# A change to a kernel

A Trainium2 kernel in Tile for eight cores. Each change is traced through the code before it is run; then its result is given, and at the end why.

## The inputs

From the reference program:

~~~python
D_MODEL = 2048
BATCH = 1
SEQ = 1024
DEPTH = 1
CHUNK = 64
Q_BLOCK = 128
N_MIXERS = 4
BRANCH = D_MODEL
EPS = 1e-6
NEG_INF = -1e30
DIFF_V_DIM = 256
DIFF_HEADS = BRANCH // DIFF_V_DIM
DIFF_QK_DIM = DIFF_V_DIM // 2
BAND_HEAD_DIM = 64
BAND_HEADS = BRANCH // BAND_HEAD_DIM
BAND_PAST_CHUNKS = 8
BAND_PAST = BAND_PAST_CHUNKS * CHUNK
BAND_LEN = BAND_PAST + CHUNK
REL_CLIP = 256
FOX_HEAD_DIM = 128
FOX_HEADS = BRANCH // FOX_HEAD_DIM
POOL_WINDOWS = (2, 4, 8, 16)
POOL_GROUP = BRANCH // len(POOL_WINDOWS)
kernel_name = "hybrid_interleaved_streaming_encoder"
_drawn_inputs = setup_float32
def setup_float32(seed: int = 0) -> dict:
    key = jax.random.key(0)
    ks = jax.random.split(key, 24)
    f32 = jnp.float32
    def nrm(k, shape, scale):
        return jax.random.normal(k, shape, f32) * scale
    D, W = D_MODEL, BRANCH
    return {
        "x": nrm(ks[0], (BATCH, SEQ, D), 1.0),
        "c": nrm(ks[1], (BATCH, D), 1.0),
        "ada_w": nrm(ks[2], (DEPTH, D, 3 * D), 0.5 * D ** -0.5),
        "ada_b": nrm(ks[3], (DEPTH, 3 * D), 0.02),
        "norm_pre": 1.0 + nrm(ks[4], (DEPTH, D), 0.05),
        "norm_post": 1.0 + nrm(ks[5], (DEPTH, D), 0.05),
        "diff_w_in": nrm(ks[6], (D, 4 * W), D ** -0.5),
        "diff_w_out": nrm(ks[7], (W, D), W ** -0.5),
        "diff_lambda_q1": nrm(ks[8], (DIFF_QK_DIM,), 0.1),
        "diff_lambda_k1": nrm(ks[9], (DIFF_QK_DIM,), 0.1),
        "diff_lambda_q2": nrm(ks[10], (DIFF_QK_DIM,), 0.1),
        "diff_lambda_k2": nrm(ks[11], (DIFF_QK_DIM,), 0.1),
        "diff_subln": 1.0 + nrm(ks[12], (DIFF_V_DIM,), 0.05),
        "band_w_in": nrm(ks[13], (D, 4 * W), D ** -0.5),
        "band_w_out": nrm(ks[14], (W, D), W ** -0.5),
        "band_rel_bias": nrm(ks[15], (BAND_HEADS, 2 * REL_CLIP + 1), 0.5),
        "fox_w_in": nrm(ks[16], (D, 4 * W + FOX_HEADS), D ** -0.5),
        "fox_w_out": nrm(ks[17], (W, D), W ** -0.5),
        "fox_forget_bias": 2.0 + nrm(ks[18], (FOX_HEADS,), 0.5),
        "pool_w_in": nrm(ks[19], (D, 2 * W), D ** -0.5),
        "pool_w_out": nrm(ks[20], (W, D), W ** -0.5),
        "pool_group_w": nrm(ks[21], (len(POOL_WINDOWS), POOL_GROUP, POOL_GROUP), POOL_GROUP ** -0.5),
        "pool_scale": 1.0 + nrm(ks[22], (W,), 0.1),
    }
def setup_float32(seed=0):
    import zlib
    import numpy as np
    out = dict(_drawn_inputs(seed))
    spreads = {}
    factors = {'norm_pre': 3.249,
     'norm_post': 3.669,
     'diff_lambda_q1': 6.293,
     'diff_lambda_k1': 8.0,
     'diff_lambda_q2': 6.444,
     'diff_lambda_k2': 5.28,
     'diff_subln': 4.149}
    for name, (base, spread) in spreads.items():
        noise = np.random.default_rng([zlib.crc32(name.encode()), seed]).standard_normal(out[name].shape)
        drawn = base * np.exp(spread * noise) if base else spread * noise
        out[name] = __import__('jax').numpy.asarray(drawn.astype(out[name].dtype))
    for name, factor in factors.items():
        out[name] = (out[name] * factor).astype(out[name].dtype)
    return out
def setup_inputs():
    return {k: jnp.asarray(v).astype(jnp.bfloat16) for k, v in setup_float32(0).items()}
~~~

## The kernel

This version passes the check below. Lines that stand in the diff are not repeated here, as marked.

~~~python
from contextlib import ExitStack
import concourse.bass as bass
from concourse import mybir
from concourse.libnrt import PhysicalAddress, get_dma_mask_from_physical, logical_to_physical_core_id
ALL = [list(range(8))]
ACT = mybir.ActivationFunctionType
ALU = mybir.AluOpType
AX = mybir.AxisListType
BF = mybir.dt.bfloat16
F32 = mybir.dt.float32
D = 2048
S = 1024
KT = 16
EPS = 1e-6
LAMBDA_INIT = 0.8 - 0.6
QK_SCALE = 128 ** -0.5
def input_shard_spec():
    eight = ("core_a", "core_b", "hbm")
    return {"c": (None, eight), "ada_w": (None, eight, None)}
def kernel(tc, ins, outs):
    nc = tc.nc
    out = outs[0]
    x = ins["x"][0]
    ada_w = ins["ada_w"][0]
    ada_b = ins["ada_b"]
    w_in = ins["diff_w_in"]
    w_out = ins["diff_w_out"]
    with ExitStack() as ctx:
        const = ctx.enter_context(tc.sbuf_pool(name="const", bufs=1))
        big = ctx.enter_context(tc.sbuf_pool(name="big", bufs=1))
        wk = ctx.enter_context(tc.sbuf_pool(name="wk", bufs=2))
        st = ctx.enter_context(tc.sbuf_pool(name="st", bufs=4))
        early_ctx = ExitStack()
        early = early_ctx.enter_context(tc.sbuf_pool(name="early", bufs=1))
        ps_acc = ctx.enter_context(tc.psum_pool(name="ps_acc", bufs=2))
        ps_s = ctx.enter_context(tc.psum_pool(name="ps_s", bufs=2))
        ps_o = ctx.enter_context(tc.psum_pool(name="ps_o", bufs=2))
        def acc(shape, dt, name):
            return ps_acc.tile(shape, dt, name=name, tag="acc")
        def spb(shape, dt, name):
# ... lines 41 to 47 stand in the diff
            out=ident[:], in_=ident[:], pattern=[[-1, 128]], compare_op=ALU.not_equal,
            fill=1.0, base=0, channel_multiplier=1)
        half = const.tile([128, 1], F32, name="half")
# ... lines 51 to 66 stand in the diff
        AC = 512
        for n in range(0, 2 * D, AC):
            nc.sync.dma_start(out=ada[:, :, n:n + AC], in_=aw[:, :, n:n + AC])
# ... lines 70 to 80 stand in the diff
        nc.scalar.activation(th[:], csp[:], ACT.Tanh, scale=0.5)
# ... lines 82 to 108 stand in the diff
        selg = const.tile([68, 4, 1], F32, name="selg")
        nc.vector.tensor_reduce(selg[:, :, 0], ident[0:68, 0:68].rearrange("p (m g) -> p g m", g=4), axis=AX.X,
# ... lines 111 to 245 stand in the diff
        ls = const.tile([1, 2], F32, name="ls")
        nc.vector.reduce_sum(ls[:], lprod[:], axis=AX.X)
        le = const.tile([1, 2], F32, name="le")
        nc.scalar.activation(le[:], ls[:], ACT.Exp)
        lam1 = const.tile([1, 1], F32, name="lam1")
        nc.vector.tensor_tensor(lam1[:], le[:, 1:2], le[:, 0:1], ALU.subtract)
        nc.vector.tensor_scalar(lam1[:], lam1[:], -LAMBDA_INIT, None, ALU.add)
        lamp = ob([128, 1], F32, "lamp")
        nc.tensor.matmul(lamp[:], lhsT=onesf[:], rhs=lam1[:], start=True, stop=True)
        neglam = const.tile([128, 1], F32, name="neglam")
# ... lines 256 to 264 stand in the diff
                             rhs=rows[:, 768 + g * 512:768 + (g + 1) * 512],
# ... lines 266 to 294 stand in the diff
                g, mm = divmod(m, 2)
                for k in range(KT):
                    nc.tensor.matmul(p[:], lhsT=w_sb[:, k, g, mm * 128:(mm + 1) * 128],
                                     rhs=hT[:, b * 32:(b + 1) * 32, :, k],
                                     start=(k == 0), stop=(k == KT - 1))
                nc.scalar.activation(qkT[:, m, b * 512:(b + 1) * 512], p[:], ACT.Copy,
                                     scale=QK_SCALE if g == 0 else 1.0)
        def scores(i):
            nk = (i + 1) * 128
            sums = st.tile([128, 2], F32, name="sums")
            mx = st.tile([128, 2], F32, name="mx")
            P = []
            for m in range(2):
                sp = spb([128, 1024], F32, "sp")
                for c in range(0, nk, 512):
                    w = min(512, nk - c)
                    last = c + w == nk
                    nc.tensor.matmul(sp[:, c:c + w], lhsT=qkT[:, m, i * 128:(i + 1) * 128],
                                     rhs=qkT[:, 2 + m, c:c + w], start=True, stop=not last)
                    if last:
                        nc.tensor.matmul(sp[:, nk - 64:nk], lhsT=mq[:], rhs=mk[:], start=False, stop=True)
                nc.vector.tensor_reduce(mx[:, m:m + 1], sp[:, 0:nk], axis=AX.X, op=ALU.max, negate=True)
                pm = wk.tile([128, S], BF, name=f"pm{m}")
                nc.scalar.activation(pm[:, 0:nk], sp[:, 0:nk], ACT.Exp, bias=mx[:, m:m + 1],
                                     accum_out=sums[:, m:m + 1])
                P.append(pm)
            return P, sums
        def attend(i, cc, P, sums):
            nk = (i + 1) * 128
            tot = st.tile([128, 2], F32, name="tot")
            nc.vector.reciprocal(tot[:], sums[:])
            nl = st.tile([128, 1], F32, name="nl")
            nc.vector.tensor_tensor(nl[:], tot[:, 1:2], neglam[:], ALU.mult)
            nc.vector.tensor_scalar(P[1][:, 0:nk], P[1][:, 0:nk], nl[:], None, ALU.mult)
            at = P[0]
            nc.vector.scalar_tensor_tensor(at[:, 0:nk], P[0][:, 0:nk], tot[:, 0:1], P[1][:, 0:nk],
                                           ALU.mult, ALU.add)
            atp = ob([128, S], BF, "atp")
            for kb in range(i + 1):
                nc.tensor.transpose(atp[:, kb * 128:(kb + 1) * 128], at[:, kb * 128:(kb + 1) * 128], ident[:])
            aT = wk.tile([128, S], BF, name="aT")
            nc.scalar.copy(aT[:, 0:nk], atp[:, 0:nk])
            op = ob([128, 256], F32, "op")
            for kb in range(i + 1):
                nc.tensor.matmul(op[:], lhsT=aT[:, kb * 128:(kb + 1) * 128], rhs=v_sb[:, kb, :],
                                 start=(kb == 0), stop=(kb == i))
            oss = st.tile([128, 1], F32, name="oss")
            junk2 = wk.tile([128, 256], BF, name="junk2", tag="jk")
            nc.scalar.activation(junk2[:], op[:], ACT.Square, scale=1.0 / 16, accum_out=oss[:])
            nc.vector.tensor_scalar(oss[:], oss[:], EPS, None, ALU.add)
            ors = st.tile([128, 1], F32, name="ors")
            nc.gpsimd.tensor_tensor(ors[:], oss[:], half[:], ALU.pow)
            og = wk.tile([128, 256], BF, name="og", bufs=4)
            nc.vector.scalar_tensor_tensor(og[:], op[:], ors[:], zg[:, i, :], ALU.mult, ALU.mult)
            b, t = divmod(i, 2)
            n = cc.remote_dma_broadcast_einops(orecv[b][t * 16:(t + 1) * 16, :, :], og[:], remote_sem=sem_o[b],
                                               rearrange="R (S j) c -> S j R c")
            if t == 1:
                cc.wait_inc(sem_o[b], 2 * n, acquire=[orecv[b][:]])
        G = const.tile([128, 512], BF, name="G")
        def gate():
            gp = acc([128, 512], F32, "gp")
            for k in range(2):
                for q in range(4):
                    nc.tensor.matmul(gp[q * 32:(q + 1) * 32, :], lhsT=cact[:, k:k + 1].to_broadcast([128, 32]),
                                     rhs=adag[:, k, q * 512:(q + 1) * 512],
                                     start=(k == 0), stop=(k == 1), tile_position=(0, q * 32))
            grow = wk.tile([128, 512], BF, name="grow", tag="jk")
            nc.vector.tensor_copy(grow[:], gp[:])
            glow = wk.tile([128, 512], BF, name="glow", tag="jk")
            nc.vector.tensor_tensor(glow[:], gp[:], grow[:], ALU.subtract)
            for i, (src, sem) in enumerate(((grow, sem_gate), (glow, sem_gate2))):
                n = cc.remote_dma_broadcast_einops(gall[i * 32:(i + 1) * 32, :], src[::32, :], remote_sem=sem,
                                                   repeat="R p c -> S (R p) c")
                cc.wait_inc(sem, n, acquire=[gall[i * 32:(i + 1) * 32, :]])
        def gate2():
            gb = acc([128, 512], F32, "gb")
            nc.tensor.matmul(gb[:], lhsT=sel[:].rearrange("q g i -> q (g i)"), rhs=gall[:], start=True, stop=True)
            nc.vector.tensor_tensor(G[:], gb[:], gpost[:], ALU.mult)
        def out_body(b):
            orows = orecv[b][:].rearrange("p r c -> p (r c)")
            if b % 2 == 0:
                op = acc([128, KT, 32], BF, "orp")
                yp = acc([128, 512], F32, "yp")
            else:
                both = spb([128, 1024], F32, "both")
                yp = both[:, 0:512]
                op = both[:, 512:768].bitcast(BF).rearrange("p (k j) -> p k j", j=32)
            for k in range(KT):
                nc.tensor.transpose(op[:, k, :], orows[:, k * 128:(k + 1) * 128], ident[0:32, 0:32])
            oT = wk.tile([128, KT, 32], BF, name="oT")
            nc.vector.tensor_copy(oT[:], op[:])
            for k in range(KT):
                for g in range(4):
                    nc.tensor.matmul(yp[g * 32:(g + 1) * 32, :], lhsT=oT[:, k, :],
                                     rhs=wo[k // 4][:, k % 4, g * 512:(g + 1) * 512],
                                     start=(k == 0), stop=(k == KT - 1), tile_position=(0, g * 32))
            return yp
        def out_norm(b, yp):
            junk3 = wk.tile([128, 512], BF, name="junk3", tag="jk")
            yss = st.tile([128, 1], F32, name="yss")
            nc.scalar.activation(junk3[:], yp, ACT.Square, scale=D ** -0.5, accum_out=yss[:])
            yg = wk.tile([128, 512], F32, name="yg")
            nc.vector.tensor_tensor(yg[:], yp, G[:], ALU.mult)
            ssp = ob([128, 1], F32, "ssp")
            nc.tensor.matmul(ssp[:], lhsT=quad[:].rearrange("p g i -> p (g i)"), rhs=yss[:], start=True, stop=True)
            yv = st.tile([128, 1], F32, name="yv")
            nc.vector.tensor_scalar(yv[:], ssp[:], EPS, None, ALU.add)
            yrs = st.tile([128, 1], F32, name="yrs")
            nc.gpsimd.tensor_tensor(yrs[:], yv[:], half[:], ALU.pow)
            fin = every[:, b, 0, :]
            nc.vector.scalar_tensor_tensor(fin, yg[:], yrs[:], xres[:, b, :], ALU.mult, ALU.add)
        def to_rank0(bs):
            for arm in tc.SwitchCoreId([mybir.EngineType.Pool, mybir.EngineType.SP], n=512):
                rank = arm.logical % 8
                if rank == 0:
                    for b in bs:
                        cc.wait_inc(sem_f[b], arrivals, acquire=[every[:, b]])
                        write_out(b)
                else:
                    node = arm.node_id_4
                    dst = logical_to_physical_core_id(arm.logical - rank, node)
                    pa = PhysicalAddress.from_phys(dst, node_id=node)
                    mask = get_dma_mask_from_physical(arm.pa.phys, dst)
                    for b in bs:
                        cc.remote_dma(every[:, b, rank, :], every[:, b, 0, :], remote_sem=sem_f[b],
                                      pid=pa.pnc, routing_id=pa.rid, dma_engine_mask=mask)
        def write_out(b):
            for g in range(4):
                for t in range(2):
                    r0 = b * 256 + t * 128
                    p0 = g * 32 + t * 16
                    nc.sync.dma_start(
                        out=out[0, r0:r0 + 128, g * 512:(g + 1) * 512].rearrange("(r j) c -> j r c", j=16),
                        in_=every[p0:p0 + 16, b, :, :])
# ... lines 430 to 438 stand in the diff
        late = ctx.enter_context(tc.sbuf_pool(name="late", bufs=1, reuse_waits="tile"))
        wov = w_out.rearrange("(kt p) n -> p kt n", p=128)
        wo = []
        for k in range(0, KT, 4):
            wot = late.tile([128, 4, D], BF, name=f"wo{k}")
            nc.sync.dma_start(out=wot[:], in_=wov[:, k:k + 4, :])
            wo.append(wot)
        for i in range(4):
            attend(i, cc, *scores(i))
        proj_qk(1)
        gate2()
        proj_vz(4)
        s4 = scores(4)
        proj_vz(5)
        attend(4, cc, *s4)
        s5 = scores(5)
        proj_vz(6)
        attend(5, cc, *s5)
        s6 = scores(6)
        proj_vz(7)
        cc1.close()
        every = big.tile([128, 4, 8, 512], BF, name="every", tag="w_sb")
        with tc.collective(replica_groups=ALL, shared_outs=[orecv[3][:], every[:]], sems=5) as cc:
            sem_o.append(cc.sems[0])
            sem_f = cc.sems[1:5]
            attend(6, cc, *s6)
            attend(7, cc, *scores(7))
            y0 = out_body(0)
            out_norm(0, y0)
            y1 = out_body(1)
            out_norm(1, y1)
            y2 = out_body(2)
            to_rank0((0, 1))
            out_norm(2, y2)
            y3 = out_body(3)
            to_rank0((2,))
            out_norm(3, y3)
            to_rank0((3,))
~~~

## The check

Each version is built for the chip and then run in the instruction-level simulator with its race detector on. The run must end, and the outputs must be finite and agree with the reference within bounds. A version can fail by a data race, a semaphore race, a deadlock, NaN or inf, wrong values, a read of memory that it has not written, or a refusal by the build. The simulator fills memory that was never written with NaN and refuses most reads of bytes that still belong to an earlier tile. Tile gives a tile its slot at its first write; tiles of one tag take their slots in the order in which the code first writes them, while other ready work may be reordered; a deadlock over slots is found when the kernel is built.

## Change 1, to the kernel above

~~~diff
--- before.py
+++ after.py
@@ -41,7 +41,44 @@
             return ps_s.tile(shape, dt, name=name, tag="sp")
         def ob(shape, dt, name):
             return ps_o.tile(shape, dt, name=name, tag="o")
-        rows_act = nc.scalar.snap(nc.scalar.partition_id() * 16)
+        qkT = big.tile([128, 4, S], BF, name="qkT")
+        v_sb = big.tile([128, 8, 256], BF, name="v_sb")
+        zg = big.tile([128, 8, 256], BF, name="zg")
+        gs = const.tile([128, 256], BF, name="gs")
+        hT = big.tile([128, 64, 16, KT], BF, name="hT")
+        orecv = [big.tile([32, 8, 256], BF, name=f"orecv{b}") for b in range(4)]
+        xr = early.tile([128, 2, 8, KT, 16], BF, name="xr")
+        hA = early.tile([128, KT, 256], BF, name="hA")
+        mall = const.tile([128, 9, 32], F32, name="mall")
+        gall = const.tile([68, 512], BF, name="gall")
+        w_sb = big.tile([128, KT, 4, 256], BF, name="w_sb", tag="w_sb")
+        ww = w_in.rearrange("(kt p) n -> p kt n", p=128)
+        aw = ada_w.rearrange("(kt p) n -> p kt n", p=128)
+        xres = big.tile([128, 4, 512], BF, name="xres")
+        rows = early.tile([1, 512 + 256 + D], BF, name="rows")
+        adag = early.tile([128, 2, D], BF, name="adag")
+        def h_tile(t, k):
+            return hA[:, k, t * 128:(t + 1) * 128] if t < 2 else hT[:, t * 8:(t + 1) * 8, :, k]
+        def evac_v(t, p):
+            nc.vector.tensor_copy(v_sb[:, t, :], p)
+        def evac_z(t, p):
+            tz = wk.tile([128, 256], F32, name="tz")
+            nc.scalar.activation(tz[:], p, ACT.Tanh, scale=0.5)
+            nc.vector.scalar_tensor_tensor(zg[:, t, :], tz[:], 1.0, p, ALU.add, ALU.mult)
+        def sub_gain(t):
+            nc.gpsimd.tensor_tensor(zg[:, t, :], zg[:, t, :], gs[:], ALU.mult)
+        def proj(t, ga, gb):
+            p = acc([128, (gb - ga) * 256], F32, "pvz")
+            for k in range(KT):
+                nc.tensor.matmul(p[:], lhsT=h_tile(t, k), rhs=w_sb[:, k, ga:gb, :],
+                                 start=(k == 0), stop=(k == KT - 1))
+            return p
+        def load_w(g, k0, k1):
+            nc.sync.dma_start(out=w_sb[:, k0:k1, g, :], in_=ww[:, k0:k1, bass.ds(c0 + g * D, 256)])
+        def after(dst, src):
+            nc.vector.tensor_copy(dst, src)
+        start = ExitStack()
+        start.enter_context(tc.manual_schedule())
         ident = const.tile([128, 128], BF, name="ident")
         nc.gpsimd.memset(ident[:], 0.0)
         nc.gpsimd.affine_select(
@@ -51,16 +88,14 @@
         nc.vector.memset(half[:], -0.5)
         ones = const.tile([1, 128], BF, name="ones")
         nc.vector.memset(ones[:], 1.0)
-        wz = const.tile([128, 512], BF, name="wz")
-        nc.vector.memset(wz[:], 0.0)
+        onesf = const.tile([1, 128], F32, name="onesf")
+        nc.vector.memset(onesf[:], 1.0)
         cs = const.tile([2, 128], BF, name="cs")
         cg = const.tile([48, 128], BF, name="cg")
         ada = early.tile([128, 2, 2 * D], BF, name="ada")
-        aw = ada_w.rearrange("(kt p) n -> p kt n", p=128)
-        w_sb = big.tile([128, KT, 4, 256], BF, name="w_sb", tag="w_sb")
-        ww = w_in.rearrange("(kt p) n -> p kt n", p=128)
         xown = early.tile([128, D], BF, name="xown")
         nc.sync.dma_start(out=cs[:], in_=ins["c"][0].rearrange("(a b) -> a b", b=128))
+        rows_act = nc.scalar.snap(nc.scalar.partition_id() * 16)
         nc.scalar.dma_start(out=xown[:], in_=x.rearrange("(t r) c -> t r c", t=8)[:, bass.ds(rows_act, 16), :])
         nc.scalar.dma_start(out=cg[0:16, :], in_=ins["norm_pre"][0].rearrange("(a b) -> a b", b=128))
         nc.scalar.dma_start(out=cg[16:48, :], in_=ada_b[0, 0:2 * D].rearrange("(a b) -> a b", b=128))
@@ -70,11 +105,15 @@
         pid = nc.sync.partition_id()
         c0 = nc.sync.snap(pid * 256)
         r16 = nc.sync.snap(pid * 16)
-        def load_w(g, k0, k1, fence):
-            if fence is not None:
-                nc.vector.tensor_copy(w_sb[0:1, k0, g, 0:1], fence)
-            nc.sync.dma_start(out=w_sb[:, k0:k1, g, :], in_=ww[:, k0:k1, bass.ds(c0 + g * D, 256)])
-        load_w(2, 0, 4, None)
+        load_w(2, 0, 4)
+        cc1 = ExitStack()
+        cc = cc1.enter_context(tc.collective(
+            replica_groups=ALL,
+            shared_outs=[xr[:], hT[:], mall[:, 0:8, :], gall[0:64, :]] + [o[:] for o in orecv[0:3]], sems=12))
+        sem_mod, sem_gate, sem_gate2, sem_h01, sem_h47 = cc.sems[0:5]
+        sem_h = cc.sems[5:7]
+        sem_x = cc.sems[7:9]
+        sem_o = list(cc.sems[9:12])
         csp = ob([128, 2], BF, "csp")
         nc.tensor.transpose(csp[:], cs[:], ident[0:2, 0:2])
         th = const.tile([128, 2], F32, name="th")
@@ -82,27 +121,151 @@
         cact = const.tile([128, 2], BF, name="cact")
         nc.vector.tensor_scalar(th[:], th[:], 0.5, 0.5, ALU.mult, ALU.add)
         nc.vector.tensor_tensor(cact[:], th[:], csp[:], ALU.mult)
-        invd = const.tile([128, 1], F32, name="invd")
-        nc.vector.tensor_scalar(invd[:], cact[:, 0:1], 0.0, 1.0 / D, ALU.mult, ALU.add)
-        rootd = const.tile([128, 1], F32, name="rootd")
-        nc.vector.tensor_scalar(rootd[:], cact[:, 0:1], 0.0, D ** -0.5, ALU.mult, ALU.add)
-        warm = acc([128, 512], F32, "warm")
-        def spin(n, dep):
-            for _ in range(n):
-                nc.tensor.matmul(warm[:], lhsT=dep, rhs=wz[:], start=True, stop=True)
-        hT = big.tile([128, 64, 16, KT], BF, name="hT")
-        orecv = [big.tile([32, 8, 256], BF, name=f"orecv{b}") for b in range(4)]
-        xr = early.tile([128, 2, 8, KT, 16], BF, name="xr")
-        mall = const.tile([128, 9, 32], F32, name="mall")
-        gall = const.tile([68, 512], BF, name="gall")
-        cc1 = ExitStack()
-        cc = cc1.enter_context(tc.collective(
-            replica_groups=ALL,
-            shared_outs=[xr[:], hT[:], mall[:, 0:8, :], gall[0:64, :]] + [o[:] for o in orecv[0:3]], sems=11))
-        sem_mod, sem_gate, sem_h47 = cc.sems[0:3]
-        sem_h23, sem_h01, sem_gate2 = cc.sems[3:6]
-        sem_x = cc.sems[6:8]
-        sem_o = list(cc.sems[8:11])
+        mq = const.tile([128, 128], BF, name="mq")
+        nc.gpsimd.memset(mq[:], 0.0)
+        nc.gpsimd.memset(mq[:, 0:64], 1.0)
+        mk = const.tile([128, 64], BF, name="mk")
+        nc.gpsimd.memset(mk[:], -1e30 / 128)
+        mp = acc([128, 32], F32, "mp")
+        def mod_cols(n0, n1):
+            for n in range(n0, n1):
+                for k in range(2):
+                    nc.tensor.matmul(mp[:, n:n + 1], lhsT=ada[:, k, n * 128:(n + 1) * 128], rhs=cact[:, k:k + 1],
+                                     start=(k == 0), stop=(k == 1))
+        mod_cols(0, 20)
+        ss = st.tile([128, 1], F32, name="ss")
+        sq = st.tile([128, 2], F32, name="sq")
+        xh = xown[:].rearrange("p (a b) -> p a b", a=2)
+        xn = early.tile([128, 2, 1024], BF, name="xn")
+        xl = early.tile([128, 2, 1024], BF, name="xl")
+        nc.scalar.activation(xl[:, 0, :], xh[:, 0, :], ACT.Square, scale=D ** -0.5, accum_out=sq[:, 0:1])
+        nc.vector.scalar_tensor_tensor(xl[:, 1, :], xh[:, 1, :], 1.0 / D, xh[:, 1, :], ALU.mult, ALU.mult,
+                                       accum_out=sq[:, 1:2])
+        nc.vector.scalar_tensor_tensor(ss[:], sq[:, 0:1], EPS, sq[:, 1:2], ALU.add, ALU.add)
+        rs = st.tile([128, 1], F32, name="rs")
+        nc.gpsimd.tensor_tensor(rs[:], ss[:], half[:], ALU.pow)
+        for q in range(2):
+            nc.vector.tensor_scalar(xn[:, q, :], xh[:, q, :], rs[:], None, ALU.mult)
+        tx = ob([128, KT, 32], BF, "tx")
+        for k in range(KT):
+            nc.tensor.transpose(tx[:, k, :], xn[0:32, k // 8, (k % 8) * 128:(k % 8) * 128 + 128], ident[0:32, 0:32])
+        mod_cols(20, 24)
+        xs = early.tile([128, 2, KT, 16], BF, name="xs")
+        def send_x(t):
+            m = cc.remote_dma_broadcast_einops(
+                xr[:, t].rearrange("p r k j -> p r (k j)"), xs[:, t].rearrange("p k j -> p (k j)"),
+                remote_sem=sem_x[t], repeat="R p c -> S p R c")
+            cc.wait_inc(sem_x[t], m, acquire=[xr[:, t]])
+        nc.vector.tensor_copy(xs[:, 0, 0:8, :], tx[:, 0:8, 0:16])
+        nc.scalar.copy(xs[:, 0, 8:16, :], tx[:, 8:16, 0:16])
+        send_x(0)
+        xp = [spb([128, 8, 128], F32, "tp") for q in range(2)]
+        cgp = ob([128, 48], BF, "cgp")
+        nc.tensor.transpose(cgp[:], cg[:], ident[0:48, 0:48])
+        npre = const.tile([128, KT], F32, name="npre")
+        nc.vector.tensor_copy(npre[:], cgp[:, 0:16])
+        nc.vector.tensor_copy(mall[:, 8, 0:16], cgp[:, 16:32])
+        nc.vector.tensor_scalar(mall[:, 8, 16:32], cgp[:, 32:48], 1.0, None, ALU.add)
+        mod_cols(24, 28)
+        mod_cols(28, 32)
+        mpart = const.tile([128, 32], F32, name="mpart")
+        def low(q):
+            nc.vector.scalar_tensor_tensor(xl[:, q, :], xh[:, q, :], rs[:], xn[:, q, :], ALU.mult, ALU.subtract)
+        def full(q):
+            for kk in range(8):
+                for i, part in enumerate((xn, xl)):
+                    nc.tensor.matmul(xp[q][:, kk, :], lhsT=part[:, q, kk * 128:(kk + 1) * 128], rhs=ident[:],
+                                     start=(i == 0), stop=(i == 1))
+        nc.vector.tensor_copy(mpart[:], mp[:])
+        n = cc.remote_dma_broadcast_einops(mall[:, 0:8, :], mpart[:], remote_sem=sem_mod, repeat="R p c -> S p R c")
+        cc.wait_inc(sem_mod, n, acquire=[mall[:, 0:8, :]])
+        after(w_sb[0:1, 4:16:4, 2, 0:1], mpart[0:1, 0:3])
+        for k in range(4, KT, 4):
+            load_w(2, k, k + 4)
+        low(0)
+        low(1)
+        full(0)
+        full(1)
+        mod = const.tile([128, 32], F32, name="mod")
+        nc.vector.tensor_reduce(mod[:], mall[:].rearrange("p r m -> p m r"), axis=AX.X, op=ALU.add)
+        bcol = mod[:, 0:16]
+        acol = const.tile([128, KT], F32, name="acol")
+        nc.vector.tensor_tensor(acol[:], mod[:, 16:32], npre[:], ALU.mult)
+        def modulate(t):
+            for k in range(KT):
+                dst = hA[:, k, t * 128:(t + 1) * 128].rearrange("p (r j) -> p r j", j=16)
+                if k % 3 == 2:
+                    nc.scalar.activation(dst, xr[:, t, :, k, :], ACT.Identity,
+                                         scale=acol[:, k:k + 1], bias=bcol[:, k:k + 1])
+                else:
+                    nc.vector.tensor_scalar(dst, xr[:, t, :, k, :], acol[:, k:k + 1], bcol[:, k:k + 1],
+                                            ALU.mult, ALU.add)
+        def send_h(ta, tb, ho, sem):
+            m = cc.remote_dma_broadcast_einops(
+                hT[:, ta * 8:tb * 8].rearrange("p (t r) j k -> p t r (j k)", r=8),
+                ho[:].rearrange("p t j k -> p t (j k)"),
+                remote_sem=sem, repeat="R p t c -> S p t R c")
+            cc.wait_inc(sem, m, acquire=[hT[:, ta * 8:tb * 8]])
+        def cols(c, n):
+            return c.unsqueeze(1).to_broadcast([128, n, c.shape[1]])
+        def own_h(ta, tb, name):
+            n = (tb - ta) * 16
+            ho = early.tile([128, tb - ta, 16, KT], BF, name=name)
+            hm = early.tile([128, 32, KT], F32, name=name + "m", tag="hm")
+            for q in range(2):
+                nc.vector.tensor_tensor(
+                    hm[:, 0:n, q * 8:(q + 1) * 8],
+                    xp[q][:, :, ta * 16:tb * 16].rearrange("p k j -> p j k"),
+                    cols(acol[:, q * 8:(q + 1) * 8], n), ALU.mult)
+            nc.vector.tensor_tensor(ho[:].rearrange("p t j k -> p (t j) k"), hm[:, 0:n], cols(bcol, n), ALU.add)
+            return ho
+        h47 = early.tile([128, 4, 16, KT], BF, name="h47")
+        def own_h47(k0, k1):
+            for k in range(k0, k1):
+                src = xp[k // 8][:, k % 8, 64:128].rearrange("p (t j) -> p t j", j=16)
+                nc.scalar.activation(h47[:, :, :, k], src, ACT.Identity, scale=acol[:, k:k + 1], bias=bcol[:, k:k + 1])
+        modulate(0)
+        nc.vector.tensor_copy(xs[:, 1, 0:8, :], tx[:, 0:8, 16:32])
+        nc.scalar.copy(xs[:, 1, 8:16, :], tx[:, 8:16, 16:32])
+        send_x(1)
+        v0 = proj(0, 2, 3)
+        h2 = own_h(2, 3, "h2")
+        send_h(2, 3, h2, sem_h[0])
+        h3 = own_h(3, 4, "h3")
+        send_h(3, 4, h3, sem_h[1])
+        after(w_sb[0:1, 0:16:8, 3, 0:1], h3[0:1, 0, 0, 0:2])
+        load_w(3, 0, 8)
+        load_w(3, 8, KT)
+        after(w_sb[0:1, 0, 1, 0:1], h3[0:1, 0, 0, 0:1])
+        load_w(1, 0, KT)
+        own_h47(0, 4)
+        modulate(1)
+        evac_v(0, v0[:])
+        v1 = proj(1, 2, 3)
+        h01 = own_h(0, 2, "h01")
+        send_h(0, 2, h01, sem_h01)
+        after(w_sb[0:1, 0, 0, 0:1], h01[0:1, 0, 0, 0:1])
+        load_w(0, 0, KT)
+        own_h47(4, KT)
+        send_h(4, 8, h47, sem_h47)
+        evac_v(1, v1[:])
+        evac_v(2, proj(2, 2, 3)[:])
+        evac_v(3, proj(3, 2, 3)[:])
+        for i, nme in enumerate(("q1", "k1", "q2", "k2")):
+            nc.sync.dma_start(out=rows[:, i * 128:(i + 1) * 128], in_=ins["diff_lambda_" + nme][:].unsqueeze(0))
+        nc.sync.dma_start(out=rows[:, 512:768], in_=ins["diff_subln"][:].unsqueeze(0))
+        nc.sync.dma_start(out=rows[:, 768:], in_=ins["norm_post"][:, :])
+        nc.sync.dma_start(out=adag[:], in_=aw[:, :, 2 * D:])
+        nc.sync.dma_start(out=gall[64:68, :], in_=ada_b[0, 2 * D:].rearrange("(a b) -> a b", b=512))
+        for g in range(4):
+            for t in range(2):
+                p0 = g * 32 + t * 16
+                nc.sync.dma_start(
+                    out=xres[p0:p0 + 16, :, :],
+                    in_=x.rearrange("(b t r) c -> t r b c", b=4, t=2)[t, bass.ds(r16, 16), :, g * 512:(g + 1) * 512])
+        for t in range(4):
+            evac_z(t, proj(t, 3, 4)[:])
+        start.close()
         quad = const.tile([128, 4, 32], F32, name="quad")
         nc.vector.tensor_reduce(quad[:, 0, :], ident[:].rearrange("p (b i) -> p i b", i=32), axis=AX.X, op=ALU.add)
         nc.vector.tensor_copy(quad[:, 1:4, :], quad[:, 0:1, :].to_broadcast([128, 3, 32]))
@@ -111,135 +274,6 @@
                                 op=ALU.add)
         sel = const.tile([68, 4, 32], BF, name="sel")
         nc.vector.tensor_copy(sel[:], selg[:].to_broadcast([68, 4, 32]))
-        mq = const.tile([128, 128], BF, name="mq")
-        nc.gpsimd.memset(mq[:], 0.0)
-        nc.gpsimd.memset(mq[:, 0:64], 1.0)
-        mk = const.tile([128, 64], BF, name="mk")
-        nc.gpsimd.memset(mk[:], -1e30 / 128)
-        ss = st.tile([128, 1], F32, name="ss")
-        sq = st.tile([128, 2], F32, name="sq")
-        xh = xown[:].rearrange("p (a b) -> p a b", a=2)
-        xn = early.tile([128, 2, 1024], BF, name="xn")
-        xl = early.tile([128, 2, 1024], BF, name="xl")
-        nc.scalar.activation(xl[:, 0, :], xh[:, 0, :], ACT.Square, scale=rootd[:], accum_out=sq[:, 0:1])
-        nc.vector.scalar_tensor_tensor(xl[:, 1, :], xh[:, 1, :], invd[:], xh[:, 1, :], ALU.mult, ALU.mult,
-                                       accum_out=sq[:, 1:2])
-        nc.vector.scalar_tensor_tensor(ss[:], sq[:, 0:1], EPS, sq[:, 1:2], ALU.add, ALU.add)
-        rs = st.tile([128, 1], F32, name="rs")
-        nc.gpsimd.tensor_tensor(rs[:], ss[:], half[:], ALU.pow)
-        mp = acc([128, 32], F32, "mp")
-        for n in range(32):
-            for k in range(2):
-                nc.tensor.matmul(mp[:, n:n + 1], lhsT=ada[:, k, n * 128:(n + 1) * 128], rhs=cact[:, k:k + 1],
-                                 start=(k == 0), stop=(k == 1))
-        mpart = const.tile([128, 32], F32, name="mpart")
-        nc.vector.tensor_copy(mpart[0:1, 0:1], rs[0:1, :])
-        nc.vector.tensor_copy(mpart[:], mp[:])
-        n = cc.remote_dma_broadcast_einops(mall[:, 0:8, :], mpart[:], remote_sem=sem_mod, repeat="R p c -> S p R c")
-        cc.wait_inc(sem_mod, n, acquire=[mall[:, 0:8, :]])
-        load_w(2, 4, KT, mpart[0:1, 0:1])
-        for q in range(2):
-            nc.vector.tensor_scalar(xn[:, q, :], xh[:, q, :], rs[:], None, ALU.mult)
-        tx = ob([128, KT, 32], BF, "tx")
-        for k in range(KT):
-            nc.tensor.transpose(tx[:, k, :], xn[0:32, k // 8, (k % 8) * 128:(k % 8) * 128 + 128], ident[0:32, 0:32])
-        xs = early.tile([128, 2, KT, 16], BF, name="xs")
-        def send_x(t):
-            if t > 0:
-                nc.vector.tensor_copy(xs[0:1, t, 0, 0:1], mpart[0:1, 0:1])
-            for q in range(2):
-                eng = nc.vector.tensor_copy if q == 0 else nc.scalar.copy
-                eng(xs[:, t, q * 8:(q + 1) * 8, :], tx[:, q * 8:(q + 1) * 8, t * 16:(t + 1) * 16])
-            m = cc.remote_dma_broadcast_einops(
-                xr[:, t].rearrange("p r k j -> p r (k j)"), xs[:, t].rearrange("p k j -> p (k j)"),
-                remote_sem=sem_x[t], repeat="R p c -> S p R c")
-            cc.wait_inc(sem_x[t], m, acquire=[xr[:, t]])
-        send_x(0)
-        send_x(1)
-        xp = []
-        for q in range(2):
-            nc.vector.scalar_tensor_tensor(xl[:, q, :], xh[:, q, :], rs[:], xn[:, q, :], ALU.mult, ALU.subtract)
-            tp = spb([128, 8, 128], F32, "tp")
-            for kk in range(8):
-                for i, part in enumerate((xn, xl)):
-                    nc.tensor.matmul(tp[:, kk, :], lhsT=part[:, q, kk * 128:(kk + 1) * 128], rhs=ident[:],
-                                     start=(i == 0), stop=(i == 1))
-            xp.append(tp)
-        cgp = ob([128, 48], BF, "cgp")
-        nc.tensor.transpose(cgp[:], cg[:], ident[0:48, 0:48])
-        npre = const.tile([128, KT], F32, name="npre")
-        nc.vector.tensor_copy(npre[:], cgp[:, 0:16])
-        nc.vector.tensor_copy(mall[:, 8, 0:16], cgp[:, 16:32])
-        nc.vector.tensor_scalar(mall[:, 8, 16:32], cgp[:, 32:48], 1.0, None, ALU.add)
-        mod = const.tile([128, 32], F32, name="mod")
-        nc.vector.tensor_reduce(mod[:], mall[:].rearrange("p r m -> p m r"), axis=AX.X, op=ALU.add)
-        bcol = mod[:, 0:16]
-        acol = const.tile([128, KT], F32, name="acol")
-        nc.vector.tensor_tensor(acol[:], mod[:, 16:32], npre[:], ALU.mult)
-        hA = early.tile([128, KT, 256], BF, name="hA")
-        def modulate(t):
-            for k in range(KT):
-                dst = hA[:, k, t * 128:(t + 1) * 128].rearrange("p (r j) -> p r j", j=16)
-                if k % 2 == 0:
-                    nc.vector.tensor_scalar(dst, xr[:, t, :, k, :], acol[:, k:k + 1], bcol[:, k:k + 1],
-                                            ALU.mult, ALU.add)
-                else:
-                    nc.scalar.activation(dst, xr[:, t, :, k, :], ACT.Identity,
-                                         scale=acol[:, k:k + 1], bias=bcol[:, k:k + 1])
-        def send_h(ta, tb, ho, sem):
-            tot = 0
-            for t in range(ta, tb):
-                tot += cc.remote_dma_broadcast_einops(
-                    hT[:, t * 8:(t + 1) * 8].rearrange("p r j k -> p r (j k)"),
-                    ho[:, t - ta].rearrange("p j k -> p (j k)"),
-                    remote_sem=sem, repeat="R p c -> S p R c")
-            cc.wait_inc(sem, tot, acquire=[hT[:, ta * 8:tb * 8]])
-        def cols(c, n):
-            return c.unsqueeze(1).to_broadcast([128, n, c.shape[1]])
-        def own_h(ta, tb, name):
-            n = (tb - ta) * 16
-            ho = early.tile([128, tb - ta, 16, KT], BF, name=name)
-            hm = early.tile([128, n, KT], F32, name=name + "m", tag="hm")
-            for q in range(2):
-                nc.vector.tensor_tensor(
-                    hm[:, :, q * 8:(q + 1) * 8],
-                    xp[q][:, :, ta * 16:tb * 16].rearrange("p k j -> p j k"),
-                    cols(acol[:, q * 8:(q + 1) * 8], n), ALU.mult)
-            nc.vector.tensor_tensor(ho[:].rearrange("p t j k -> p (t j) k"), hm[:], cols(bcol, n), ALU.add)
-            return ho
-        modulate(0)
-        modulate(1)
-        h23 = own_h(2, 4, "h23")
-        send_h(2, 4, h23, sem_h23)
-        load_w(3, 0, KT, h23[0:1, 0, 0, 0:1])
-        load_w(1, 0, KT, h23[0:1, 0, 0, 0:1])
-        load_w(0, 0, KT, h23[0:1, 0, 0, 0:1])
-        h01 = own_h(0, 2, "h01")
-        h47 = early.tile([128, 4, 16, KT], BF, name="h47")
-        for k in range(KT):
-            src = xp[k // 8][:, k % 8, 64:128].rearrange("p (t j) -> p t j", j=16)
-            nc.scalar.activation(h47[:, :, :, k], src, ACT.Identity, scale=acol[:, k:k + 1], bias=bcol[:, k:k + 1])
-        send_h(0, 2, h01, sem_h01)
-        send_h(4, 8, h47, sem_h47)
-        rows = early.tile([1, 512 + 256 + D], BF, name="rows")
-        nc.vector.tensor_copy(rows[:, 0:896:128], h23[0:1, 0, 0, 0:7])
-        for i, nme in enumerate(("q1", "k1", "q2", "k2")):
-            nc.sync.dma_start(out=rows[:, i * 128:(i + 1) * 128], in_=ins["diff_lambda_" + nme][:].unsqueeze(0))
-        nc.sync.dma_start(out=rows[:, 512:768], in_=ins["diff_subln"][:].unsqueeze(0))
-        nc.sync.dma_start(out=rows[:, 768:], in_=ins["norm_post"][:, :])
-        adag = early.tile([128, 2, D], BF, name="adag")
-        nc.vector.tensor_copy(adag[0:1, 0, 0:1], h01[0:1, 0, 0, 0:1])
-        nc.sync.dma_start(out=adag[:], in_=aw[:, :, 2 * D:])
-        nc.sync.dma_start(out=gall[64:68, :], in_=ada_b[0, 2 * D:].rearrange("(a b) -> a b", b=512))
-        xres = big.tile([128, 4, 512], BF, name="xres")
-        for g in range(4):
-            for t in range(2):
-                p0 = g * 32 + t * 16
-                nc.sync.dma_start(
-                    out=xres[p0:p0 + 16, :, :],
-                    in_=x.rearrange("(b t r) c -> t r b c", b=4, t=2)[t, bass.ds(r16, 16), :, g * 512:(g + 1) * 512])
-        onesf = const.tile([1, 128], F32, name="onesf")
-        nc.vector.memset(onesf[:], 1.0)
         lprod = early.tile([1, 2, 128], F32, name="lprod")
         lqk4 = rows[:, 0:512].rearrange("p (a b c) -> p a b c", a=2, b=2)
         nc.vector.tensor_tensor(lprod[:], lqk4[:, :, 0, :], lqk4[:, :, 1, :], ALU.mult)
@@ -256,9 +290,9 @@
         nc.vector.tensor_copy(neglam[:], lamp[:])
         gsp = ob([128, 256], F32, "gsp")
         nc.tensor.matmul(gsp[:], lhsT=ones[:], rhs=rows[:, 512:768], start=True, stop=True)
-        gs = const.tile([128, 256], BF, name="gs")
-        nc.gpsimd.tensor_copy(gs[0:1, 0:1], hT[0:1, 31, 0, 0:1])
         nc.scalar.activation(gs[:], gsp[:], ACT.Copy, scale=0.5 * (1.0 - LAMBDA_INIT))
+        for t in range(4):
+            sub_gain(t)
         gpp = ob([128, 512], F32, "gpp")
         for g in range(4):
             nc.tensor.matmul(gpp[g * 32:(g + 1) * 32, :], lhsT=ones[:, 0:32],
@@ -266,29 +300,11 @@
                              start=True, stop=True, tile_position=(0, g * 32))
         gpost = const.tile([128, 512], BF, name="gpost")
         nc.scalar.copy(gpost[:], gpp[:])
-        qkT = big.tile([128, 4, S], BF, name="qkT")
-        v_sb = big.tile([128, 8, 256], BF, name="v_sb")
-        zg = big.tile([128, 8, 256], BF, name="zg")
-        def evac_v(t, p):
-            nc.vector.tensor_copy(v_sb[:, t, :], p)
-        def evac_z(t, p):
-            tz = wk.tile([128, 256], F32, name="tz")
-            nc.scalar.activation(tz[:], p, ACT.Tanh, scale=0.5)
-            sz = wk.tile([128, 256], BF, name="sz")
-            nc.vector.scalar_tensor_tensor(sz[:], tz[:], 1.0, p, ALU.add, ALU.mult)
-            nc.gpsimd.tensor_tensor(zg[:, t, :], sz[:], gs[:], ALU.mult)
-        def h_tile(t, k):
-            return hA[:, k, t * 128:(t + 1) * 128] if t < 2 else hT[:, t * 8:(t + 1) * 8, :, k]
-        def proj(t, ga, gb):
-            p = acc([128, (gb - ga) * 256], F32, "pvz")
-            for k in range(KT):
-                nc.tensor.matmul(p[:], lhsT=h_tile(t, k), rhs=w_sb[:, k, ga:gb, :],
-                                 start=(k == 0), stop=(k == KT - 1))
-            return p
         def proj_vz(t):
             p = proj(t, 2, 4)
             evac_v(t, p[:, 0:256])
             evac_z(t, p[:, 256:512])
+            sub_gain(t)
         def proj_qk(b):
             for m in (0, 2, 1, 3):
                 p = acc([128, 512], F32, "pqk")
@@ -430,9 +446,6 @@
         arrivals = sum(
             bin(get_dma_mask_from_physical(logical_to_physical_core_id(r, 0), logical_to_physical_core_id(0, 0))).count("1")
             for r in range(1, 8))
-        for g, ev in ((2, evac_v), (3, evac_z)):
-            for t in range(4):
-                ev(t, proj(t, g, g + 1)[:])
         proj_qk(0)
         gate()
         early_ctx.close()
~~~

### Trace

1. The diff in order.
 - `evac_z` writes `zg` directly, and `sub_gain` multiplies by `gs` in place.
 - `start` opens `tc.manual_schedule()`. `wz`, `warm` and `spin` go. `onesf` and `rows_act` move.
 - `load_w` loses its fence argument. The collective moves up with `sems=12`, and its names are re-sliced.
 - `invd` and `rootd` become immediates, and `mod_cols` splits the `mp` loop.
 - `xs`, `xp`, `cgp`, `low` and `full` are reordered. The fences of `load_w` become `after(...)`. `own_h` runs on t=2, t=3 and t=0..1. `send_h` becomes one einops call.
 - Group 2 and group 3 projections for t=0..3 move inside the manual part, which ends at `start.close()`.
 - `sub_gain(0..3)` follows `gs`, `proj_vz` gains a `sub_gain`, and the late loop over g=2,3 goes.

2. Names. Is any removed name still read? `spin`, `warm`, `wz`, `invd`, `rootd` and `sem_h23` have no remaining use. `load_w` closes over `c0`, assigned at `c0 = nc.sync.snap(pid * 256)` before `load_w(2, 0, 4)`. `r16` precedes the `xres` loads. `gs` has its tile call at the top, its first write in `nc.scalar.activation(gs[:], ...)`, and its first read in the `sub_gain` loop after that. The new `start` variable does not touch the keyword `start=`. All close.

3. Semaphores. `cc.sems[0:5]`, `[5:7]`, `[7:9]` and `[9:12]` use 12 of 12 with no overlap. `sem_o` gets three entries, and the fourth is appended in the second collective as before. `sem_mod`, both `sem_h`, both `sem_x`, `sem_h01` and `sem_h47` each have one send and one `wait_inc` with the returned count. No wait can be met by another transfer's increments.

4. `send_h` shapes. For h2 (ta=2, tb=3), the destination `hT[:, 16:24]` becomes [128, 1, 8, 256] and the source [128, 1, 256]. For h01 the destination is [128, 2, 8, 256] and for h47 [128, 4, 8, 256]. With `"R p t c -> S p t R c"`, rank R lands in row r=R of each t, where the old per-t loop put it. The acquired ranges 16:24, 24:32, 0:16 and 32:64 cover all 64 rows of `hT`. `proj(2)` reads 16:24, `proj(3)` reads 24:32, and `proj_qk(0)` reads 0:32, all acquired earlier in the code.

5. PSUM slots in fixed order. Tag "acc", two slots: `mp` takes one and is freed by `mpart`. `v0` takes the second. `v1` takes the first again. `proj(2)` stands after `evac_v(1, ...)` in the code, and later tiles alternate. Tag "o": `csp`, then `tx`, then `cgp` in the slot of `csp`, which `cact` has finished with. `tx` lives until the `xs[:, 1]` copies, and no third "o" tile is needed before them. Tag "sp": both `tp` tiles are first written in `full(0)` and `full(1)`, and are last read by `own_h47(4, KT)`, before any `scores`. No slot cycle appears.

6. Can engine order form a cycle?
 - PE order: `csp`, columns 0..19, `tx`, columns 20..23, `cgp`, columns 24..31, `full`, `v0`, `v1`, `proj(2)`, `proj(3)`, then group 3.
 - `full` waits for `low`, which precedes the `mod` reduction on VectorE. So VectorE does not read a `mod_cols` result or wait for the exchange before feeding `full`, apart from `mpart`, whose matmuls precede `full` on PE.
 - `v0` needs `modulate(0)` and all of group 2. The loads of k=4..15 wait for `after(w_sb[0:1, 4:16:4, 2, 0:1], ...)`, which needs only `mpart`.
 - `evac_v(0)` on VectorE waits for `v0`. Behind it sits `h01`, and the `load_w(0)` fence needs `h01`. Group 0 is not read until `proj_qk`.
 - `modulate(1)` needs `xr[:, 1]`, whose `xs` copies stand before it on both engines.
 - ScalarE runs `own_h47(0, 4)` before `modulate(1)` and the rest later, needing only `xp`, `acol` and `bcol`.
 No edge points back.

7. Across cores: can a core wait for data that a peer sends only after its own wait? The order on every core is x0, mod, x1, h2, h3, h01, h47. Each send is written before its wait and depends on earlier exchanges only. x1 follows `modulate(0)`, which needs x0 and mod. h2 needs mod. h01 additionally follows `evac_v(0)`, which needs only local weights and x0. Even if a wait blocks its whole engine, every peer issues that send before its own wait for the same exchange.

8. PSUM contents. `mp` column n has k=0 with `start` and k=1 immediately after it. The Trainium skill's PSUM page says `first_mm` clears bits over the bank, not data, so finished columns survive. Pauses between `mod_cols` calls fall only between columns. `full` keeps its two-part groups adjacent. `tx` is copied by VectorE and ScalarE from one bank. `xp` is read by VectorE and ScalarE in turns. Tile serialises any same-bank pair of two engines within a tensor, and manual scheduling is an order choice; nothing printed turns dependencies off.

9. Unwritten reads. `hm` is now [128, 32, 16] F32, with only 0:n written; the read is `hm[:, 0:n]`, so n=16 is safe. `mall[:, 8, :]` is filled by both `cgp` copies before the reduction, and `mall[:, 0:8, :]` is acquired. `xl` is first scratch for the squares and then rewritten whole by `low(0)` and `low(1)` before `full`. `gall[64:68]` is loaded before `gate2`. `w_sb` fence elements are written first and overwritten by their loads: 4, 8, 12 for group 2; 0, 8 for group 3; 0 for groups 1 and 0.

10. Fence operand shapes. `w_sb[0:1, 4:16:4, 2, 0:1]` is [1, 3, 1] and `mpart[0:1, 0:3]` is [1, 3]. Likewise [1, 2, 1] meets `h3[0:1, 0, 0, 0:2]`, [1, 2]. Would `tensor_copy` refuse differing ranks? Element counts agree (3 and 2), and the extra dimension has size 1, so the data mapping is unambiguous. Matmuls in this code already take operands of differing rank, but `tensor_copy` is another builder. Whether it compares shape tuples is not printed. This stays an open build risk, without a line that proves a refusal.

11. `evac_z` and `sub_gain` operands. The `scalar_tensor_tensor` has `tz` in SBUF and `p` in PSUM, so there is one PSUM input, within the limit the Trainium skill's PSUM page gives for VectorE. The output is bf16 in SBUF. `sub_gain` on GpSimd touches only `zg` and `gs`, both SBUF. Each t is gained once: 0..3 in the new loop, 4..7 in `proj_vz`. `attend(i)` reads `zg[:, i, :]` after that write. The product is still the bf16 output of the `scalar_tensor_tensor` times `gs`, as with the old `sz`.

12. Arithmetic and space. The immediates `D ** -0.5` and `1.0 / D` equal the constants built by `rootd` and `invd`. `modulate` divides k by 3 rather than 2 between engines, with the same formula. `wz` (1 KiB) and two `sz` buffers disappear; `h2` plus `h3` equal `h23`; `hm` keeps its 2 KiB. Space does not grow meaningfully.

13. Context nesting. `cc1` opens inside `start` and closes after it. They are separate `ExitStack` objects, so Python allows this. What the builder thinks of a collective outliving the manual block is not shown.

14. Weighing. No certain fault was found. The riskiest new access is the group-2 and group-3 projection inside the fixed order, reading `hT` while peers fill it; `cc.wait_inc(sem, m, acquire=[hT[:, ta * 8:tb * 8]])` closes it. The residual risks are a build refusal over the [1, 3, 1] against [1, 3] copy, or over the overlapping contexts. The forecast is a pass.

Verdict before the run: it passes the check (chance of passing: 75 in 100).

### Result

The version passed the check.

## Why change 1 passed

A near version read memory that it had not written, or went out of bounds:

~~~text
concourse.bass_interp.WorkerFailure: Worker process crashed during simulation: 1 (exit code 1), 2 (exit code 1), 3 (exit code 1), 4 (exit code 1), 5 (exit code 1), 6 (exit code 1), 7 (exit code 1), 8 (exit code 1)
Worker 1 raised RuntimeError: Attempt to read data for sbuf tensor gs_121 (id: 9) accessed memory that's uninitialized
(The other workers' errors are in this exception's `raised`, and on stderr.)
~~~

From that version to this one:

~~~diff
--- before.py
+++ after.py
@@ -65,7 +65,7 @@
             tz = wk.tile([128, 256], F32, name="tz")
             nc.scalar.activation(tz[:], p, ACT.Tanh, scale=0.5)
-            sz = wk.tile([128, 256], BF, name="sz", bufs=4)
-            nc.vector.scalar_tensor_tensor(sz[:], tz[:], 1.0, p, ALU.add, ALU.mult)
-            nc.gpsimd.tensor_tensor(zg[:, t, :], sz[:], gs[:], ALU.mult)
+            nc.vector.scalar_tensor_tensor(zg[:, t, :], tz[:], 1.0, p, ALU.add, ALU.mult)
+        def sub_gain(t):
+            nc.gpsimd.tensor_tensor(zg[:, t, :], zg[:, t, :], gs[:], ALU.mult)
         def proj(t, ga, gb):
             p = acc([128, (gb - ga) * 256], F32, "pvz")
@@ -292,4 +292,6 @@
         nc.tensor.matmul(gsp[:], lhsT=ones[:], rhs=rows[:, 512:768], start=True, stop=True)
         nc.scalar.activation(gs[:], gsp[:], ACT.Copy, scale=0.5 * (1.0 - LAMBDA_INIT))
+        for t in range(4):
+            sub_gain(t)
         gpp = ob([128, 512], F32, "gpp")
         for g in range(4):
@@ -303,4 +305,5 @@
             evac_v(t, p[:, 0:256])
             evac_z(t, p[:, 256:512])
+            sub_gain(t)
         def proj_qk(b):
             for m in (0, 2, 1, 3):
~~~

The place most easily broken is the gain `gs`. The change moves the gate projections for t=0..3 ahead of `start.close()`, while `gs` is filled only afterwards by `nc.scalar.activation(gs[:], gsp[:], ACT.Copy, scale=0.5 * (1.0 - LAMBDA_INIT))`. A reader of `gs` inside `evac_z` would be traced before that write, so no dependency could make it wait.

The near version had that reader: `nc.gpsimd.tensor_tensor(zg[:, t, :], sz[:], gs[:], ALU.mult)`. Its message names `gs_121` as uninitialized, which fits these lines.

Here `evac_z` writes only the ungained product to `zg`, and `sub_gain(t)` for t=0..3 stands after the write of `gs`. For t=4..7 it follows `evac_z` in `proj_vz`, called later still. So all eight rows are gained once, after `gs` exists and before `attend` reads them.

The deciding rule comes from the code's order and the message: dependencies are tracked per instruction as traced, so a read traced before the only write gets no producer. In the kernel before the change, the same multiply was safe because the group 3 loop over t=0..3 stood after the write of `gs`.

On a chip. No chip run of this version is shown, and a pass in the simulator leaves that open.

The trace in hindsight. The forecast was right. Step 11 decided it: each t is gained once, after `gs`; step 2 set the write before the first read.

Step 6's conclusion holds: the copy `mpart[:]` from `mp[:]` stands on VectorE before `low(0)` and waits for all 32 columns, whose matmuls precede `full` on PE, so no cycle follows.

Step 7 is false where it says that `evac_v(0)` "needs only local weights and x0". `v0` reads `hA`, which `modulate(0)` writes with `acol` and `bcol`, so it needs the mod exchange too. That exchange is sent earlier on every core, so the step's conclusion stands.

Step 14 names `hT` as the riskiest access; the near version failed at `gs` instead.

Step 8 rests on a guess about manual scheduling ("nothing printed turns dependencies off"). The pass settles for the build the rank doubt of step 10 and the nesting doubt of step 13.

To carry over. When projections are moved ahead of constant setup, check every operand of their evacuation helper, such as a gain tile, for a write traced before the first call, and split off the part that needs the later constant.
